# A change to a kernel

A Trainium2 kernel in Tile. Each change is traced through the code before it is run; then its result is given, and at the end why.

## The inputs

From the reference program:

~~~python
D_MODEL = 1024
BATCH = 1
SEQ = 512
DEPTH = 2
GRID_W = 64
D_GROUP = 256
N_GROUPS = 4
D_MIX = N_GROUPS * D_GROUP
HEAD_DIM = 64
CONV_A_WIDTH = 31
CONV_B_WIDTH = 3
SWA_Q_HEADS = D_GROUP // HEAD_DIM
SWA_KV_HEADS = 2
SWA_WINDOW = 128
SWA_BLOCK = 128
NA_HEADS = D_GROUP // HEAD_DIM
NA_KH_MAX = 8
NA_KW = 16
ROPE_THETA = 10000.0
EPS = 1e-6
NEG_INF = -1e30
SPLIT_SIZES = (
    D_GROUP, D_GROUP, D_GROUP,
    D_GROUP, D_GROUP, D_GROUP, D_GROUP,
    SWA_Q_HEADS * HEAD_DIM, SWA_KV_HEADS * HEAD_DIM,
    SWA_KV_HEADS * HEAD_DIM, D_GROUP,
    NA_HEADS * HEAD_DIM, NA_HEADS * HEAD_DIM,
    NA_HEADS * HEAD_DIM, D_GROUP,
)
D_IN = sum(SPLIT_SIZES)
POOL_GROUPS = 4
POOL_GROUP_DIM = D_MODEL // 16
POOL_WIDTH = POOL_GROUPS * POOL_GROUP_DIM
POOL_WINDOWS = (2, 4, 8, 16)
MLA_HEADS = 8
MLA_NOPE_DIM = D_MODEL // 16
MLA_ROPE_DIM = D_MODEL // 32
MLA_V_DIM = D_MODEL // 16
MLA_Q_RANK = 3 * D_MODEL // 8
MLA_KV_RANK = D_MODEL // 4
Q_BLOCK = 128
LRU_HEADS = 4
def setup_inputs(seed=0):
    out = dict(first_inputs(seed))
    for name, value in second_inputs(seed + 1).items():
        if name != "x":
            out[name + "_2"] = value
    return out
def setup_inputs(seed=0):
    import zlib
    import numpy as np
    out = dict(_drawn_inputs(seed))
    spreads = {}
    factors = {'conv_a_b': 4.096,
     'ln_a_g': 3.239,
     'ln_a_b': 8.0,
     'swa_sink': 8.0,
     'na_rpb': 8.0,
     'g_q_2': 8.0,
     'g_kv_2': 6.788,
     'b_lru_a_2': 48.336,
     'b_lru_x_2': 23.309,
     'b_gate_2': 8.0}
    for name, (base, spread) in spreads.items():
        noise = np.random.default_rng([zlib.crc32(name.encode()), seed]).standard_normal(out[name].shape)
        drawn = base * np.exp(spread * noise) if base else spread * noise
        out[name] = __import__('jax').numpy.asarray(drawn.astype(out[name].dtype))
    for name, factor in factors.items():
        out[name] = (out[name] * factor).astype(out[name].dtype)
    return out
~~~

## The kernel

This version passes the check below. Parts that the changes do not touch are left out, as marked.

~~~python
from contextlib import ExitStack
import numpy as np
import concourse.bass as bass
import concourse.tile as tile
from concourse import mybir
from concourse._compat import with_exitstack
F32 = mybir.dt.float32
F32R = mybir.dt.float32r
I32 = mybir.dt.int32
AF = mybir.ActivationFunctionType
ALU = mybir.AluOpType
AX = mybir.AxisListType
PSUM = bass.MemoryType.PSUM
P = 128
S = 512
D = 1024
KD = D // P
DEPTH = 2
EPS = 1e-6
NEG = -1e30
FLOOR = -3.0e38
CH = 1024
WORK = 11
PROBS = 2
RAW, WBUF = 2, 2
AU, AV, AZ, BB, BC, BX, BZ, CQ, CK, CV, CZ, DQ, DK, DV, DZ = 0, 2, 4, 6, 8, 10, 12, 14, 16, 17, 18, 20, 22, 24, 26
SWA_ORDER = (0, 2, 1, 3)
_VECS = [
    ("norm_g", DEPTH, D), ("conv_a_b", DEPTH, 256), ("ln_a_g", DEPTH, 256), ("ln_a_b", DEPTH, 256),
    ("final_norm_g", 1, D), ("g_mix_2", DEPTH, D), ("pool_scale_2", DEPTH, 256), ("g_q_2", DEPTH, 384),
    ("g_kv_2", DEPTH, 256), ("conv_b_2", DEPTH, 256), ("b_lru_a_2", DEPTH, 256), ("b_lru_x_2", DEPTH, 256),
    ("lru_lambda_2", DEPTH, 256), ("b_gate_2", DEPTH, 3072), ("g_ffn_2", DEPTH, D), ("g_final_2", 1, D),
]
_CONVS = [("conv_a_w", DEPTH, 31), ("conv_b_w", DEPTH, 3), ("conv_w_2", DEPTH, 4)]
HEADED = ("w_pool_grp_2", "w_lru_a_2", "w_lru_x_2")
VCOL = {}
# ... lines 37 to 43 left out
NVEC = _n
@with_exitstack
def two_blocks(ctx: ExitStack, tc: tile.TileContext, g: dict):
    nc = tc.nc
    V, A, G, T = nc.vector, nc.scalar, nc.gpsimd, nc.tensor
    cst = ctx.enter_context(tc.tile_pool(name="cst", bufs=1))
    wp = ctx.enter_context(tc.tile_pool(name="wp", bufs=1))
    ap_ = ctx.enter_context(tc.tile_pool(name="act", bufs=1))
    ps = ctx.enter_context(tc.tile_pool(name="ps", bufs=1, space=PSUM))
    cnt = [0]
    def uniq(n):
        cnt[0] += 1
        return f"{n}_{cnt[0]}"
    def work(n="w", shape=(P, S), dt=F32):
        return ap_.tile(list(shape), dt, tag="work", name=uniq(n), bufs=WORK)
    def gate(n="g", shape=(P, S), dt=F32):
        return ap_.tile(list(shape), dt, tag="gate", name=uniq(n), bufs=16)
    def hl(n="hl", dt=F32R):
        return ap_.tile([P, S], dt, tag="hl", name=uniq(n), bufs=32)
    def small(n="s", dt=F32):
        return ap_.tile([P, 8], dt, tag="small", name=uniq(n), bufs=24)
    def mmps(n="mm"):
        return ps.tile([P, S], F32, tag="mm", name=uniq(n), bufs=3)
    def auxps(n="aux"):
        return ps.tile([P, S], F32, tag="aux", name=uniq(n), bufs=1)
    def scps(n="sc"):
        return ps.tile([P, S], F32, tag="sc", name=uniq(n), bufs=2)
    def tps(n="t"):
        return ps.tile([P, S], F32, tag="t", name=uniq(n), bufs=1)
    def ops(n="o"):
        return ps.tile([P, S], F32, tag="o", name=uniq(n), bufs=1)
    x = [ap_.tile([P, S], F32, tag=f"x{k}", name=f"x{k}", bufs=1) for k in range(KD)]
    vec = cst.tile([P, NVEC], F32, name="vec")
    nc.sync.dma_start(out=vec, in_=g["vec"])
    nc.sync.dma_start(out=x[0], in_=g["xT"][0:P, :])
    def col(name, l, c):
        o, w = VCOL[name]
        o += l * w + c
        return vec[:, o : o + 1]
    def const(name, shape):
        t = cst.tile(list(shape), F32, name="c_" + name)
        nc.sync.dma_start(out=t, in_=g[name])
        return t
    ones = cst.tile([P, P], F32, name="ones")
    G.memset(ones, 1.0)
    mean256 = cst.tile([P, P], F32, name="mean256")
    G.memset(mean256, 1.0 / 256)
    ident_r = cst.tile([P, P], F32R, name="ident_r")
    def split(src, hi, lo, scale=None, n=None):
        if scale is None:
            A.activation(hi, src, AF.Copy)
            V.tensor_tensor(lo, src, hi.bitcast(F32), op=ALU.subtract)
        else:
            A.activation(hi, src, AF.Copy, scale=scale)
            V.scalar_tensor_tensor(lo, src, scale, hi.bitcast(F32), op0=ALU.mult, op1=ALU.subtract)
    def split_tile(src, scale=None, n="h"):
        hi, lo = hl(n + "h"), hl(n + "l")
        split(src, hi, lo, scale)
        return hi, lo
    def weights(dram, kk, m):
        n = kk * m
        raw = wp.tile([P, CH], F32, tag="raw", name=uniq("raw"), bufs=RAW)
        nc.sync.dma_start(out=raw[:, :n], in_=dram)
        hi = wp.tile([P, CH], F32R, tag="whi", name=uniq("whi"), bufs=WBUF)
        lo = wp.tile([P, CH], F32R, tag="wlo", name=uniq("wlo"), bufs=WBUF)
        split(raw[:, :n], hi[:, :n], lo[:, :n])
        h = hi[:, :n].rearrange("p (k m) -> p k m", k=kk)
        l = lo[:, :n].rearrange("p (k m) -> p k m", k=kk)
        return h, l
    def mm3(out, terms):
        n = len(terms)
        for i, ((wh, wl), (xh, xl)) in enumerate(terms):
            T.matmul(out, lhsT=wh, rhs=xh, start=(i == 0), stop=False)
            T.matmul(out, lhsT=wh, rhs=xl, start=False, stop=False)
            T.matmul(out, lhsT=wl, rhs=xh, start=False, stop=(i == n - 1))
    def gemm(dram, xs, out=None, w=None):
        kk = len(xs)
        h, l = w or weights(dram, kk, P)
        out = mmps() if out is None else out
        mm3(out, [((h[:, k, :], l[:, k, :]), xs[k]) for k in range(kk)])
        return out
    def token_sums(parts, blocks=4):
        p = auxps("ss")
        for i, t in enumerate(parts):
            T.matmul(p[:, : blocks * P], lhsT=ones, rhs=t[:, : blocks * P], start=(i == 0), stop=(i == len(parts) - 1))
        ss, junk = small("ss"), work("pick")
        for b in range(blocks):
            V.tensor_tensor_reduce(out=junk[:, b * P : (b + 1) * P], in0=p[:, b * P : (b + 1) * P], in1=ident, scale=1.0,
                                   scalar=0.0, op0=ALU.mult, op1=ALU.add, accum_out=ss[:, b : b + 1])
        return ss[:, :blocks]
    def mean_eps(ss, n):
        v = small("v")[:, : ss.shape[1]]
        V.tensor_scalar(v, ss, 1.0 / n, EPS, op0=ALU.mult, op1=ALU.add)
        return v
    def rsqrt(v):
        y, t = small("y")[:, : v.shape[1]], small("t")[:, : v.shape[1]]
        V.tensor_scalar(y.bitcast(I32), v.bitcast(I32), 1, None, op0=ALU.arith_shift_right)
        V.tensor_scalar(y.bitcast(I32), y.bitcast(I32), -1.0, float(0x5F3759DF), op0=ALU.mult, op1=ALU.add)
        for _ in range(3):
            V.tensor_tensor(t, y, y, op=ALU.mult)
            V.scalar_tensor_tensor(t, t, -0.5, v, op0=ALU.mult, op1=ALU.mult)
            V.scalar_tensor_tensor(y, t, 1.5, y, op0=ALU.add, op1=ALU.mult)
        return y
    def spread(y, n="rstd"):
# ... lines 148 to 150 left out
        V.tensor_tensor(yl, y, yh.bitcast(F32), op=ALU.subtract)
# ... lines 152 to 156 left out
        r = ap_.tile([P, S], F32, tag="rstd", name=uniq(n), bufs=3)
        A.activation(r[:, : blocks * P], p[:, : blocks * P], AF.Copy)
        return r
    def rstd_of(parts, n, blocks=4):
        return spread(rsqrt(mean_eps(token_sums(parts, blocks), n)))
    class SumSq:
        def __init__(self, eng=G):
            self.acc, self.last, self.eng = None, None, eng
        def add(self, src, scale=1.0):
            sq = work("sq")[:, : src.shape[1]]
            A.activation(sq, src, AF.Square, scale=scale)
            if self.last is not None:
                if self.acc is None:
                    self.acc = self.last
                else:
                    new = work("sqa")[:, : src.shape[1]]
                    self.eng.tensor_tensor(new, self.acc, self.last, op=ALU.add)
                    self.acc = new
            self.last = sq
        def parts(self, at_once=False):
            if self.acc is None:
                return [self.last]
            if at_once:
                return [self.acc, self.last]
            new = work("sqa")[:, : self.last.shape[1]]
            V.tensor_tensor(new, self.acc, self.last, op=ALU.add)
            return [new]
    def transpose_into(out, in_):
        T.matmul(out, lhsT=in_, rhs=ident, is_transpose=True, start=True, stop=True)
    def rope(t, pm, cos, sin, out):
        rot = auxps("rot")
        T.matmul(rot, lhsT=pm, rhs=t, start=True, stop=True)
        a, b = work("ra"), work("rb")
        V.tensor_tensor(a, t, cos, op=ALU.mult)
        V.tensor_tensor(b, rot, sin, op=ALU.mult)
        V.tensor_tensor(out, a, b, op=ALU.add)
    class Probs:
        def __init__(self, keys):
            self.keys = keys
            self.off = [0]
            for b0, b1 in keys:
                self.off.append(self.off[-1] + (b1 - b0) * P)
        def rows(self, i):
            return self.p[:, self.off[i] : self.off[i + 1]]
        def block(self, i, b):
            o = self.off[i] + (b - self.keys[i][0]) * P
            return self.p[:, o : o + P]
        def softmax(self, score, mask_of, scale, sinks=None, norm=A):
            self.p = ap_.tile([P, 10 * P], F32, tag="prob", name=uniq("p"), bufs=PROBS)
            m, sm = small("m")[:, :4], small("sm")[:, :4]
            for i, (b0, b1) in enumerate(self.keys):
                sc = scps()
                n = (b1 - b0) * P
                score(sc[:, :n], i, b0, b1)
                V.tensor_tensor_reduce(out=self.rows(i), in0=sc[:, :n], in1=mask_of(i), scale=1.0, scalar=FLOOR,
                                       op0=ALU.add, op1=ALU.max, accum_out=m[:, i : i + 1])
                if i == 1:
                    yield
            nm = small("nm")[:, :4]
            if sinks is None:
                V.tensor_scalar(nm, m, -scale, None, op0=ALU.mult)
            else:
                V.tensor_scalar(nm, m, -scale, sinks[1], op0=ALU.mult, op1=ALU.min)
            yield
            for i in range(4):
                A.activation(self.rows(i), self.rows(i), AF.Exp, bias=nm[:, i : i + 1], scale=scale,
                             accum_out=sm[:, i : i + 1])
            if sinks is not None:
                es = small("es")[:, :4]
                A.activation(es, nm, AF.Exp, bias=sinks[0])
                V.tensor_tensor(sm, sm, es, op=ALU.add)
            rs = small("rs")[:, :4]
            V.reciprocal(rs, sm)
            for i in range(4):
                if norm is A:
                    A.activation(self.rows(i), self.rows(i), AF.Copy, scale=rs[:, i : i + 1])
                else:
                    V.tensor_scalar(self.rows(i), self.rows(i), rs[:, i : i + 1], None, op0=ALU.mult)
            yield
    def pv_blocks(pr, v, out):
        for i, (b0, b1) in enumerate(pr.keys):
            n = (b1 - b0) * P
            pt = tps()
            for b in range(b0, b1):
                transpose_into(pt[:, (b - b0) * P : (b - b0 + 1) * P], pr.block(i, b))
            pts = ap_.tile([P, S], F32, tag="pth", name=uniq("pt"), bufs=2)
            A.activation(pts[:, :n], pt[:, :n], AF.Copy)
            for b in range(b0, b1):
                T.matmul(out[:, i * P : (i + 1) * P], lhsT=v(b), rhs=pts[:, (b - b0) * P : (b - b0 + 1) * P],
                         start=(b == b0), stop=(b == b1 - 1))
            if i % 2:
                yield
    def pv_band(pr, v, out):
        for b in range(4):
            q0, q1 = max(b - 1, 0), min(b + 2, 4)
            w = (q1 - q0) * P
            pt = tps()
            for i in range(q0, q1):
                transpose_into(pt[:, (i - q0) * P : (i - q0 + 1) * P], pr.block(i, b))
            hi = ap_.tile([P, S], F32R, tag="pth", name=uniq("pth"), bufs=2)
            lo = ap_.tile([P, S], F32R, tag="ptl", name=uniq("ptl"), bufs=2)
            split(pt[:, :w], hi[:, :w], lo[:, :w])
            vv = v(b)
            seen = q1 if b in (0, 3) else b + 1
            T.matmul(out[:, q0 * P : seen * P], lhsT=vv, rhs=hi[:, : (seen - q0) * P], start=(b == 0), stop=False)
            if seen < q1:
                T.matmul(out[:, seen * P : q1 * P], lhsT=vv, rhs=hi[:, (seen - q0) * P : w], start=False, stop=False)
            T.matmul(out[:, q0 * P : q1 * P], lhsT=vv, rhs=lo[:, :w], start=False, stop=(b == 3))
            if b % 2:
                yield
    def gated(z_ps, R):
        z = work("z")
        V.tensor_tensor(z, z_ps, R, op=ALU.mult)
        t = work("tz")
        A.activation(t, z, AF.Tanh, scale=0.5)
        zz = work("zz")
        V.scalar_tensor_tensor(zz, t, 1.0, z, op0=ALU.add, op1=ALU.mult)
        return zz
    def scaled(p, R, n="e", alloc=work):
        t = alloc(n)
        V.tensor_tensor(t, p, R, op=ALU.mult)
        return t
    first_w = weights(g["w_in"][0, CQ], KD, P)
    for k in range(1, KD):
        nc.sync.dma_start(out=x[k], in_=g["xT"][k * P : (k + 1) * P, :])
# ... lines 282 to 287 left out
    hvec = cst.tile([P, NVEC], F32, name="hvec")
    V.tensor_scalar(hvec, vec, 0.5, None, op0=ALU.mult)
    def hcol(name, l, c):
        o, w = VCOL[name]
        o += l * w + c
        return hvec[:, o : o + 1]
    A.activation(ident_r, ident, AF.Copy)
    R = rstd_of(sq.parts(), D)
    class Side:
        def __init__(self, pieces):
            self.pieces, self.got = dict(pieces), {}
            self.order = [n for n, _ in pieces]
        def __getitem__(self, name):
            if name not in self.got:
                self.got[name] = self.pieces[name]()
            return self.got[name]
        def beside(self, main, steps, taps=(), per=0):
            taps = iter(taps)
            done = 0
            for n, _ in enumerate(main):
                while done < len(self.order) and done * steps <= n * len(self.order):
                    self[self.order[done]]
                    done += 1
                for _ in range(per):
                    next(taps, lambda: None)()
            for name in self.order:
                self[name]
    for l in range(DEPTH):
        def proj(c):
            return gemm(g["w_in"][l, c], xs)
        y = [None] * 8
        def finish_y(c, src):
            y[c] = split_tile(src, None, "y")
        def values(t, alloc, n):
            tp = tps()
            for b in range(4):
                transpose_into(tp[:, b * P : (b + 1) * P], t[:, b * P : (b + 1) * P])
            tp = tp.rearrange("p (b w) -> p b w", b=4)
            out = []
            for j in range(2):
                v = alloc(n)
                vv = v.rearrange("p (b w) -> p b w", b=4)
                split(tp[:, :, 64 * j : 64 * j + 64], vv[:, :, :64], vv[:, :, 64:])
                out.append(v)
            return out
        def queries(t, alloc, n):
            out = []
            for j in range(2):
                q = alloc(n)
                a, b = slice(64 * j, 64 * j + 64), slice(64 - 64 * j, 128 - 64 * j)
                split(t[a], q[a], q[b])
                out.append(q)
            return out
        def keys(t, alloc, n):
            kh = alloc(n)
            A.activation(kh, t, AF.Copy)
            out = [kh]
            for j in range(2):
                k = alloc(n)
                a, b = slice(64 * j, 64 * j + 64), slice(64 - 64 * j, 128 - 64 * j)
                V.tensor_tensor(k[a], t[a], kh[a].bitcast(F32), op=ALU.subtract)
                A.activation(k[b], t[a], AF.Copy)
                out.append(k)
            return out
        def band(i):
            return max(i - 1, 0), min(i + 2, 4)
        band_keys = [band(i) for i in range(4)]
        def scores(q, k, j):
            a = slice(64 * j, 64 * j + 64)
            def f(out, i, b0, b1):
                qi, bs = slice(i * P, (i + 1) * P), slice(b0 * P, b1 * P)
                T.matmul(out, lhsT=q[j][a, qi], rhs=k[0][a, bs], start=True, stop=False)
                T.matmul(out, lhsT=q[j][:, qi], rhs=k[1 + j][:, bs], start=False, stop=True)
            return f
        def swa_m(i):
            b0, b1 = band(i)
            return swa_mask[:, (b0 - i + 1) * P : (b1 - i + 1) * P]
        def halves(o, dst, rows):
            u = work("oh")
            A.activation(u[rows], o[64:], AF.Copy)
            V.tensor_tensor(dst[rows], o[:64], u[rows], op=ALU.add)
        def g32(n):
            return gate(n, dt=F32R)
        ts = [scaled(gemm(g["w_in"][l, CQ + c], xs, w=first_w if l + c == 0 else None), R, "cq") for c in range(2)]
        cos, sin = hl("cos", F32), hl("sin", F32)
        nc.sync.dma_start(out=cos, in_=g["cos64"])
        nc.sync.dma_start(out=sin, in_=g["sin64"])
        if l == 0:
            pm64 = const("pm64", (P, P))
            swa_mask = const("swa_mask", (P, 3 * P))
            sink = cst.tile([P, 2 * 4], F32, name="sink")
            nc.sync.dma_start(out=sink, in_=g["sink"].to_broadcast([P, 8]))
            nsink = cst.tile([P, 2 * 4], F32, name="nsink")
            V.tensor_scalar(nsink, sink, -1.0, None, op0=ALU.mult)
        cq = []
        for c in range(2):
            t, r = ts[c], work("cqr")
            rope(t, pm64, cos, sin, r)
            cq.append(queries(r, hl, "cqx"))
        t = scaled(proj(CK), R, "ck")
        r = work("ckr")
        rope(t, pm64, cos, sin, r)
        ck = keys(r, hl, "ckx")
        cv = values(scaled(proj(CV), R, "cv"), hl, "cvx")
        hc, taps = [], []
        def tap(acc, pad, c, k):
            V.scalar_tensor_tensor(acc, pad[:, k : k + S], hcol("conv_a_w", l, c * 31 + k), acc,
                                   op0=ALU.mult, op1=ALU.add)
        for c in range(2):
            v = scaled(proj(AV + c), R, "av")
            t = work("avt")
            A.activation(t, v, AF.Tanh, scale=0.5)
            u = scaled(proj(AU + c), R, "au")
            pad = ap_.tile([P, S + 30], F32, tag="pad", name=uniq("pad"), bufs=3)
            G.memset(pad[:, :15], 0.0)
            G.memset(pad[:, S + 15 :], 0.0)
            V.scalar_tensor_tensor(pad[:, 15 : S + 15], t, 1.0, u, op0=ALU.add, op1=ALU.mult)
            acc = ap_.tile([P, S], F32, tag="hc", name=uniq("hc"), bufs=2)
            V.tensor_scalar(acc, pad[:, 0:S], hcol("conv_a_w", l, c * 31), col("conv_a_b", l, c),
                            op0=ALU.mult, op1=ALU.add)
            for k in range(1, 31):
                taps.append(lambda acc=acc, pad=pad, c=c, k=k: tap(acc, pad, c, k))
            hc.append(acc)
        def swa(side):
            for c in range(2):
                ot = work("oc")
                for j in range(2):
                    h = 4 * l + SWA_ORDER[2 * c + j]
                    pr = Probs(band_keys)
                    yield from pr.softmax(scores(cq[c], ck, j), swa_m, 0.125, (sink[:, h : h + 1], nsink[:, h : h + 1]))
                    o = ops()
                    yield from pv_band(pr, lambda b: cv[j][:, b * P : (b + 1) * P], o)
                    halves(o, ot, slice(64 * j, 64 * j + 64))
                V.tensor_tensor(ot, ot, side["zc", c], op=ALU.mult)
                finish_y(4 + c, ot)
        def scaled_tiles(p, n):
            t = work(n)
            V.tensor_tensor(t.rearrange("p (j r c) -> p r j c", j=4, r=8), p.rearrange("p (r j c) -> p r j c", j=4, r=8),
                            R.rearrange("p (r j c) -> p r j c", j=4, r=8), op=ALU.mult)
            return t
        def na(side):
            for c in range(2):
                ot = work("od")
                for j in range(2):
                    mid, ends = side["bias", c][j]
                    pr = Probs(band_keys)
                    yield from pr.softmax(scores(side["dq", c], side["dk", c], j),
                                          lambda i: ends[:, :256] if i == 0 else ends[:, 256:] if i == 3 else mid[:, :384], 1.0)
                    o = ops()
                    dv = side["dv", c]
                    yield from pv_band(pr, lambda b: dv[j][:, b * P : (b + 1) * P], o)
                    halves(o, ot, slice(64 * j, 64 * j + 64))
                yt = work("yd")
                V.tensor_tensor(yt.rearrange("p (r j c) -> p r j c", j=4, r=8), ot.rearrange("p (j r c) -> p r j c", j=4, r=8),
                                side["zd", c].rearrange("p (r j c) -> p r j c", j=4, r=8), op=ALU.mult)
                finish_y(6 + c, yt)
        def biases(c):
            out = []
            for h in (2 * c, 2 * c + 1):
                mid, ends = gate("bmid"), gate("bends")
                nc.sync.dma_start(out=mid[:, :384], in_=g["rpb"][l, h, :, :384])
                nc.sync.dma_start(out=ends, in_=g["rpb"][l, h, :, 384:])
                out.append((mid, ends))
            return out
        def scaled_keys(c):
            t = scaled_tiles(proj(DK + c), "dkr")
            A.activation(t, t, AF.Copy, scale=0.125)
            return keys(t, g32, "dk")
        def conv_b(c):
            xb = scaled(proj(BX + c), R, "bx")
            cb = scaled(proj(BC + c), R, "bc")
            pad = ap_.tile([P, S + 30], F32, tag="pad", name=uniq("padb"), bufs=3)
            G.memset(pad[:, :1], 0.0)
            G.memset(pad[:, S + 1 : S + 2], 0.0)
            V.tensor_tensor(pad[:, 1 : S + 1], cb, xb, op=ALU.mult)
            return pad
        def gate_b(c):
            pad = side["xb", c]
            acc = work("convb")
            V.tensor_scalar(acc, pad[:, 0:S], col("conv_b_w", l, c * 3), None, op0=ALU.mult)
            for k in range(1, 3):
                V.scalar_tensor_tensor(acc, pad[:, k : k + S], col("conv_b_w", l, c * 3 + k), acc,
                                       op0=ALU.mult, op1=ALU.add)
            bg = scaled(proj(BB + c), R, "bb")
            V.tensor_tensor(bg, acc, bg, op=ALU.mult)
            return bg
        def finish_b(c):
            zz = gated(proj(BZ + c), R)
            V.tensor_tensor(zz, side["hb", c], zz, op=ALU.mult)
            finish_y(2 + c, zz)
        def layer_norm():
# ... lines 479 to 481 left out
            for c in range(2):
                T.matmul(mu, lhsT=mean256, rhs=hc[c], start=(c == 0), stop=(c == 1))
            ssq = SumSq()
            for c in range(2):
                V.tensor_tensor(hc[c], hc[c], mu, op=ALU.subtract)
                ssq.add(hc[c])
            rl = rstd_of(ssq.parts(), 256)
            for c in range(2):
                V.tensor_tensor(hc[c], hc[c], rl, op=ALU.mult)
                t = work("lnt")
                A.activation(t, hc[c], AF.Tanh, bias=hcol("ln_a_b", l, c), scale=hcol("ln_a_g", l, c))
                V.tensor_scalar(hc[c], hc[c], hcol("ln_a_g", l, c), hcol("ln_a_b", l, c), op0=ALU.mult, op1=ALU.add)
                V.scalar_tensor_tensor(hc[c], t, 1.0, hc[c], op0=ALU.add, op1=ALU.mult)
        def finish_a(c):
            side["ln", 0]
            zz = gated(proj(AZ + c), R)
            V.tensor_tensor(zz, hc[c], zz, op=ALU.mult)
            finish_y(c, zz)
        made = {
            "zc": lambda c: gated(proj(CZ + c), R),
            "bias": biases,
            "dq": lambda c: queries(scaled_tiles(proj(DQ + c), "dq"), g32, "dq"),
            "dk": scaled_keys,
            "dv": lambda c: values(scaled_tiles(proj(DV + c), "dv"), g32, "dv"),
            "zd": lambda c: gated(proj(DZ + c), R),
            "xb": conv_b, "hb": gate_b, "yb": finish_b, "ya": finish_a, "ln": lambda c: layer_norm(),
        }
        order = ["zc0", "bias0", "dq0", "zc1", "dk0", "dv0", "xb0", "hb0", "yb0", "zd0", "bias1", "dq1", "dk1", "dv1", "ln0",
                 "xb1", "hb1", "zd1", "yb1", "ya0", "ya1"]
        side = Side([((n[:-1], int(n[-1])), lambda n=n: made[n[:-1]](int(n[-1]))) for n in order])
        taps = iter(taps)
        def attention():
            yield from swa(side)
            yield from na(side)
        side.beside(attention(), 8 * 5, taps, 2)
        sq = SumSq()
        last = l == DEPTH - 1
        sqf = SumSq() if last else None
        nxs = []
        for m in range(KD):
# ... lines 522 to 524 left out
            if last:
                V.tensor_scalar(x[m], x[m], col("final_norm_g", 0, m), None, op0=ALU.mult)
                sqf.add(x[m])
                nxs.append(split_tile(x[m], col("g_mix_2", 0, m), "x"))
            else:
                nxs.append(split_tile(x[m], col("norm_g", l + 1, m), "x"))
        xs = nxs
        v1 = mean_eps(token_sums(sq.parts()), D)
        if not last:
            R = spread(rsqrt(v1))
        else:
# ... lines 536 to 538 left out
            R = spread(rsqrt(v2))
# ... lines 540 to 544 left out
    o, w = VCOL["lru_lambda_2"]
    lam = vec[:, o : o + DEPTH * w]
    nl = DEPTH * w
    sp4 = cst.tile([P, nl], F32, name="sp4")
    t0, t1, t2, t3 = (cst.tile([P, nl], F32, name=f"spt{i}") for i in range(4))
    A.activation(t0, lam, AF.Abs)
    A.activation(t0, t0, AF.Exp, scale=-1.0)
    V.tensor_scalar(t1, t0, 2.0, None, op0=ALU.add)
    V.reciprocal(t1, t1)
    V.tensor_tensor(t1, t0, t1, op=ALU.mult)
    V.tensor_tensor(t2, t1, t1, op=ALU.mult)
    V.memset(t3, 1.0 / 19)
    for k in range(17, 0, -2):
        V.tensor_tensor(t3, t3, t2, op=ALU.mult)
        V.tensor_scalar(t3, t3, 1.0 / k, None, op0=ALU.add)
    V.tensor_tensor(t3, t3, t1, op=ALU.mult)
    V.tensor_scalar(t0, lam, -1.0, 0.0, op0=ALU.mult, op1=ALU.max)
    V.scalar_tensor_tensor(sp4, t3, 2.0, t0, op0=ALU.mult, op1=ALU.add)
    V.tensor_scalar(sp4, sp4, 4.0, None, op0=ALU.mult)
    invc = cst.tile([P, 2, 16], F32, name="invc")
    nc.sync.dma_start(out=invc, in_=g["invc"])
    for l in range(DEPTH):
        bdt = cst.tile([P, 6, P], F32, tag="bd", name=uniq("bd"), bufs=1)
        nc.sync.dma_start(out=bdt, in_=g["bd"][l])
        bd = {(n, c): bdt[:, 2 * i + c, :] for i, n in enumerate(HEADED) for c in range(2)}
        def proj(c):
            return gemm(g["w_in_2"][l, c], xs)
# ... lines 572 to 584 left out
            ql.append(split_tile(t, col("g_q_2", l, c), "q"))
        Rq = rstd_of(sqq.parts(), 384)
        ckv = []
        for c in range(2):
            V.tensor_tensor(kl[c], kl[c], Rk, op=ALU.mult)
            ckv.append(split_tile(kl[c], col("g_kv_2", l, c), "c"))
        kr = scaled(proj(7), R, "kr")
        krr = work("krr")
        rope(kr, pm32, cos, sin, krr)
        v = [ap_.tile([P, S], F32, tag="hc", name=uniq("v"), bufs=2) if tt < 2 else hl("v", F32) for tt in range(4)]
        def values():
            vh, vl = weights(g["w_v"][l], 2, S)
            for tt in range(4):
                ts = slice(tt * P, (tt + 1) * P)
                p = mmps("vps")
                mm3(p, [((ckv[k][0][:, ts], ckv[k][1][:, ts]), (vh[:, k, :], vl[:, k, :])) for k in range(2)])
                A.activation(v[tt], p, AF.Copy)
        q, kt, qr = {}, {}, {}
        def qk(c):
            for j in range(2):
                q[2 * c + j], kt[2 * c + j] = gate("q"), gate("k")
            if c % 2 == 0:
                t = scaled(gemm(g["w_q"][l, 4 + c // 2], ql), Rq, "qr")
                qr[c // 2] = work("qrr")
                rope(t, pm32, cos, sin, qr[c // 2])
            for j in range(2):
                r0 = 64 * (c % 2) + 32 * j
                V.tensor_copy(q[2 * c + j][64:96], qr[c // 2][r0 : r0 + 32])
            p = gemm(g["w_q"][l, c], ql)
            for j in range(2):
                V.tensor_tensor(q[2 * c + j][0:64], p[64 * j : 64 * j + 64], Rq[64 * j : 64 * j + 64], op=ALU.mult)
            p = gemm(g["w_k"][l, c], ckv)
            for j in range(2):
                A.activation(kt[2 * c + j][0:64], p[64 * j : 64 * j + 64], AF.Copy)
                A.activation(kt[2 * c + j][64:96], krr[64:96], AF.Copy)
        yo = []
        def mla(c):
            o = ops()
            for h in (2 * c, 2 * c + 1):
                def score(out, i, b0, b1):
                    T.matmul(out, lhsT=q[h][:96, i * P : (i + 1) * P], rhs=kt[h][:96, b0 * P : b1 * P], start=True, stop=True)
                pr = Probs([(0, i + 1) for i in range(4)])
                yield from pr.softmax(score, lambda i: mla_mask[:, (3 - i) * P :], 96 ** -0.5, norm=V)
                yield from pv_blocks(pr, lambda b: v[b][:, 64 * h : 64 * h + 64], o[64 * (h % 2) : 64 * (h % 2) + 64])
            ot = work("ot")
            A.activation(ot, o, AF.Copy)
            yo.append(split_tile(ot, None, "o"))
        ypool = {}
        def pool(c):
            pu = ap_.tile([P, S + 30], F32, tag="pad", name=uniq("padp"), bufs=3)
            G.memset(pu[:, :16], 0.0)
            V.tensor_tensor(pu[:, 16 : S + 16], proj(c), R, op=ALU.mult)
            cur = pu
            mixed = work("mixed")
            w = 1
            wins = (2, 4) if c == 0 else (8, 16)
            while w < wins[1]:
                nxt = ap_.tile([P, S + 30], F32, tag="pad", name=uniq("padd"), bufs=3)
                G.memset(nxt[:, :16], 0.0)
                V.tensor_tensor(nxt[:, 16 : S + 16], cur[:, 16 : S + 16], cur[:, 16 - w : S + 16 - w], op=ALU.add)
                cur = nxt
                w *= 2
                for j in range(2):
                    if w == wins[j]:
                        r0 = 64 * j
                        V.tensor_tensor(mixed[r0 : r0 + 64, 0:16], cur[r0 : r0 + 64, 16:32], invc[r0 : r0 + 64, c, :],
                                        op=ALU.mult)
                        V.tensor_scalar(mixed[r0 : r0 + 64, 16:], cur[r0 : r0 + 64, 32 : S + 16], 1.0 / w, None,
                                        op0=ALU.mult)
            V.tensor_tensor(mixed, mixed, pu[:, 16 : S + 16], op=ALU.subtract)
            p = auxps("pool")
            T.matmul(p, lhsT=bd["w_pool_grp_2", c], rhs=mixed, start=True, stop=True)
            t = work("yp")
            A.activation(t, p, AF.Copy, scale=col("pool_scale_2", l, c))
            ypool[c] = split_tile(t, None, "yp")
        ylru, lru = {}, {}
        def lru_in(c):
            pu = ap_.tile([P, S + 30], F32, tag="pad", name=uniq("padl"), bufs=3)
# ... lines 663 to 681 left out
            a2 = ap_.tile([P, S + 30], F32, tag="pad", name=uniq("a2"), bufs=3)[:, :S]
# ... lines 683 to 685 left out
        def lru_scan():
            for c in range(2):
                a2 = lru[c][1]
                A.activation(a2, a2, AF.Sqrt, scale=0.25)
            for c in range(2):
                a, a2, ti = lru[c]
                V.tensor_tensor(ti, ti, a2, op=ALU.mult)
                V.tensor_tensor_scan(a2, a, ti, 0.0, op0=ALU.mult, op1=ALU.add)
                ylru[c] = split_tile(a2, None, "yl")
        tg1 = {}
        def gate_of(i, m, alloc):
            lg = scaled(proj(10 + 8 * i + m), R, "lg")
            t = alloc("tg")
            A.activation(t, lg, AF.Tanh, bias=hcol("b_gate_2", l, 8 * i + m), scale=0.5)
            return t
        def early_gate(m):
            tg1[m] = gate_of(1, m, gate)
        pieces = [(("pool", c), lambda c=c: pool(c)) for c in range(2)] + [(("lru", c), lambda c=c: lru_in(c)) for c in range(2)]
        pieces += [(("scan", 0), lru_scan)]
        pieces += [(("gate", m), lambda m=m: early_gate(m)) for m in range(KD)]
        side = Side(pieces)
        def heads():
            for c in range(4):
                for i, _ in enumerate(mla(c)):
                    yield
                    if i == 4 and c < 2:
                        qk(c + 2)
                        yield
        side["pool", 0]
        values()
        qk(0)
        side["pool", 1]
        qk(1)
        side.beside(heads(), 42)
        mg = []
        for m in range(KD):
            tg = {0: gate_of(0, m, work), 2: gate_of(2, m, work), 1: tg1[m]}
            h, lo = weights(g["w_br"][l, m], 8, P)
            acc = None
            for i, k0, ops_ in ((0, 0, ypool), (2, 6, ylru), (1, 2, yo)):
                p = mmps("br")
                mm3(p, [((h[:, k0 + k, :], lo[:, k0 + k, :]), ops_[k]) for k in range(len(ops_))])
                t = work("mgt")
                V.scalar_tensor_tensor(t, tg[i], 1.0, p, op0=ALU.add, op1=ALU.mult)
                if acc is None:
                    acc = t
                else:
                    V.tensor_tensor(acc, acc, t, op=ALU.add)
            hi, lo = gate("mh", dt=F32R), gate("ml", dt=F32R)
            split(acc, hi, lo)
            mg.append((hi, lo))
        sq = SumSq()
        hs = []
# ... lines 739 to 744 left out
        V.tensor_tensor(rf, rf, rf, op=ALU.mult)
        Rf2 = spread(rf)
        sq = SumSq()
        nxs = []
        last = l == DEPTH - 1
        for qt in range(4):
            f = []
            for c in range(8):
# ... lines 753 to 755 left out
                V.tensor_tensor(t, t, t, op=ALU.mult)
                hi, lo = gate("fh", dt=F32R), gate("fl", dt=F32R)
                split(t, hi, lo)
                f.append((hi, lo))
            if last and qt == 3:
                break
# ... lines 762 to 769 left out
        if not last:
            xs = nxs
            R = rstd_of(sq.parts(), D)
    H = S // 2
    ws = []
    for m in range(KD):
        raw = wp.tile([P, CH], F32, tag="raw", name=uniq("raw"), bufs=RAW)
        nc.sync.dma_start(out=raw, in_=g["w_ff2_2"][DEPTH - 1, 3, m])
        w = [split_tile(raw[:, S * i : S * i + S], None, "wf") for i in range(2)]
        ws.append([tuple(t[:, P * k : P * k + P] for t in w[i]) for i in range(2) for k in range(4)])
    for hf in range(2):
        ts = slice(hf * H, (hf + 1) * H)
        sq = SumSq()
        ot = []
        for m in range(KD):
            p = mmps("mmh")[:, :H]
            mm3(p, [(ws[m][k], (f[k][0][:, ts], f[k][1][:, ts])) for k in range(KD)])
            xm = x[m][:, ts]
# ... lines 788 to 790 left out
            sq.add(xm)
            A.activation(xm, xm, AF.Copy, scale=col("g_final_2", 0, m))
        R = rstd_of(sq.parts(hf == 1), D, 2)
        for m in range(0, KD, 2):
            ot = work("out")
            for j in range(2):
                (G if m + j in (4, 7) else V).tensor_tensor(ot[:, j * H : j * H + H], x[m + j][:, ts], R[:, :H], op=ALU.mult)
            nc.sync.dma_start(out=g["out"][m * P : (m + 2) * P, ts].rearrange("(j p) t -> p j t", j=2),
                              in_=ot.rearrange("p (j t) -> p j t", j=2))
def _tiled(w, cols=None):
    n, k, e = w.shape
    return w.reshape(n, k // P, P, e // P, P).transpose(0, 3, 2, 1, 4)
def _rope_tables(half, copies):
    pos = np.arange(S, dtype=np.float32)
    d = 2 * half
    inv = (10000.0 ** (-np.arange(0, d, 2, dtype=np.float32).astype(np.float64) / d)).astype(np.float32)
    ang = (pos[:, None] * inv[None, :]).astype(np.float32).astype(np.float64)
    c, s = np.cos(ang).astype(np.float32).T, np.sin(ang).astype(np.float32).T
    return np.tile(c, (2 * copies, 1)), np.tile(s, (2 * copies, 1))
def _rotation(half):
    m = np.zeros((P, P), np.float32)
    for b in range(0, P, 2 * half):
        for i in range(half):
            m[b + half + i, b + i] = -1.0
            m[b + i, b + half + i] = 1.0
    return m
def _constants():
# ... lines 818 to 825 left out
    inv = np.empty((P, 2, 16), np.float32)
    for i, w in enumerate((2, 4, 8, 16)):
        inv[64 * (i % 2) : 64 * (i % 2) + 64, i // 2] = (1.0 / np.minimum(t, w)).astype(np.float32)
    out["invc"] = inv
    return out
def _pack(a):
    cols = []
    for name, l, w in _VECS:
        cols.append(a[name].reshape(l * w // P, P).T)
    for name, l, w in _CONVS:
        cols.append(a[name].reshape(l, w, 2, P).transpose(3, 0, 2, 1).reshape(P, l * 2 * w))
    return np.concatenate(cols, axis=1)
def _layout(a):
# ... lines 839 to 843 left out
    d["w_in"] = _tiled(a["w_in"][:, :, cols])
    rows = np.arange(D)
    rows[512:768] = 512 + np.array(heads)
    d["w_out"] = _tiled(a["w_out"][:, rows, :])
    d["sink"] = a["swa_sink"].reshape(1, 8)
    pad = np.concatenate([a["na_rpb"], np.full((DEPTH, 4, 15, 1), NEG, np.float32)], axis=3)
    qr, qc = np.arange(P)[:, None] // 16, np.arange(P)[:, None] % 16
    rows, cols = [], []
    for j, tiles in ((1, (0, 1, 2)), (0, (0, 1)), (3, (2, 3))):
        key = np.concatenate([np.arange(P) + P * t for t in tiles])[None, :]
        kr, kc = key % P // 16, 16 * (key // P) + key % 16
        c0 = np.clip(16 * j + qc - 8, 0, 48)
        ok = (kc >= c0) & (kc < c0 + 16)
        rows.append(np.broadcast_to(kr - qr + 7, ok.shape))
        cols.append(np.where(ok, np.clip(kc - 16 * j - qc, -15, 15) + 15, 31))
    d["rpb"] = pad[:, :, np.concatenate(rows, axis=1), np.concatenate(cols, axis=1)]
    w = a["w_in_2"]
    d["w_in_2"] = _tiled(np.concatenate([w[..., :896], w[..., 896:928], w[..., 896:928], w[..., 896:928], w[..., 896:928],
                                         w[..., 928:]], axis=2))
    wq = a["w_q_up_2"].reshape(DEPTH, 384, 8, 96)
    d["w_q"] = _tiled(np.concatenate([wq[..., :64].reshape(DEPTH, 384, 512), wq[..., 64:].reshape(DEPTH, 384, 256)], axis=2))
    wk = a["w_kv_up_2"].reshape(DEPTH, 256, 8, 128)
    d["w_k"] = _tiled(wk[..., :64].reshape(DEPTH, 256, 512))
    d["w_v"] = wk[..., 64:].reshape(DEPTH, 2, P, 512).transpose(0, 2, 1, 3)
    d["w_br"] = _tiled(np.concatenate([a["w_pool_proj_2"], a["w_mla_o_2"], a["w_lru_proj_2"]], axis=1))
    d["w_out_2"] = _tiled(a["w_out_2"])
    d["w_ff1_2"] = _tiled(a["w_ff1_2"])
    d["w_ff2_2"] = a["w_ff2_2"].reshape(DEPTH, 4, 8, P, 8, P).transpose(0, 1, 4, 3, 2, 5)
    bd = np.zeros((DEPTH, P, 6, P), np.float32)
    for i, n in enumerate(HEADED):
        for h in range(4):
            r = slice(64 * (h % 2), 64 * (h % 2) + 64)
            bd[:, r, 2 * i + h // 2, r] = a[n][:, h]
    d["bd"] = bd
    d.update(_constants())
    return {n: np.ascontiguousarray(v) for n, v in d.items()}
def kernel(**inputs):
    import concourse.bacc as bacc
    from concourse.bass_utils import run_bass_kernel_spmd
    arrays = _layout({n: np.asarray(v) for n, v in inputs.items()})
    nc = bacc.Bacc("TRN2", target_bir_lowering=False, num_devices=1)
    g = {}
    for n, v in arrays.items():
        g[n] = nc.dram_tensor("in_" + n, v.shape, mybir.dt.from_np(v.dtype), kind="ExternalInput").ap()
    g["out"] = nc.dram_tensor("outT", (D, S), F32, kind="ExternalOutput").ap()
# ... lines 889 to 893 left out
~~~

## The check

Each version is built for the chip and then run in the instruction-level simulator with its race detector on. The run must end, and the outputs must be finite and agree with the reference within bounds. A version can fail by a data race, a semaphore race, a deadlock, NaN or inf, wrong values, a read of memory that it has not written, or a refusal by the build. The simulator fills memory that was never written with NaN and refuses most reads of bytes that still belong to an earlier tile. Tile gives a tile its slot at its first write; tiles of one tag take their slots in the order in which the code first writes them, while other ready work may be reordered; a deadlock over slots is found when the kernel is built. The race detector takes semaphore waits and drains, with what follows from them, as order. Queue order serves between TensorE's matmuls and transposes, except in the row-tile case below; on another engine it does not order a compute instruction's write after an earlier compute instruction's read, whatever the distance. It also counts as data races, when nothing orders them, two engines on one PSUM bank and 32-partition quadrant, reads included; two matmuls from different row tiles of one tiling mode into one bank and quadrant; and two Pool instructions in which different Q7 cores both read or both write the same 16 partitions, the cores being counted from each operand's start partition. A wait on an engine's compute instruction covers its earlier compute instructions. Most reads of SBUF or PSUM bytes last written under another tensor's name are refused, padding included.

## Change 1, to the kernel above

~~~diff
--- before.py
+++ after.py
@@ -20,7 +20,7 @@
 NEG = -1e30
 FLOOR = -3.0e38
 CH = 1024
-WORK = 11
+WORK = 7
 PROBS = 2
 RAW, WBUF = 2, 2
 AU, AV, AZ, BB, BC, BX, BZ, CQ, CK, CV, CZ, DQ, DK, DV, DZ = 0, 2, 4, 6, 8, 10, 12, 14, 16, 17, 18, 20, 22, 24, 26
@@ -59,7 +59,7 @@
     def gate(n="g", shape=(P, S), dt=F32):
         return ap_.tile(list(shape), dt, tag="gate", name=uniq(n), bufs=16)
     def hl(n="hl", dt=F32R):
-        return ap_.tile([P, S], dt, tag="hl", name=uniq(n), bufs=32)
+        return ap_.tile([P, S], dt, tag="hl", name=uniq(n), bufs=31)
     def small(n="s", dt=F32):
         return ap_.tile([P, 8], dt, tag="small", name=uniq(n), bufs=24)
     def mmps(n="mm"):
@@ -233,37 +233,30 @@
                 else:
                     V.tensor_scalar(self.rows(i), self.rows(i), rs[:, i : i + 1], None, op0=ALU.mult)
             yield
-    def pv_blocks(pr, v, out):
-        for i, (b0, b1) in enumerate(pr.keys):
-            n = (b1 - b0) * P
-            pt = tps()
-            for b in range(b0, b1):
-                transpose_into(pt[:, (b - b0) * P : (b - b0 + 1) * P], pr.block(i, b))
-            pts = ap_.tile([P, S], F32, tag="pth", name=uniq("pt"), bufs=2)
-            A.activation(pts[:, :n], pt[:, :n], AF.Copy)
-            for b in range(b0, b1):
-                T.matmul(out[:, i * P : (i + 1) * P], lhsT=v(b), rhs=pts[:, (b - b0) * P : (b - b0 + 1) * P],
-                         start=(b == b0), stop=(b == b1 - 1))
-            if i % 2:
-                yield
-    def pv_band(pr, v, out):
+    def pv(pr, v, out):
+        met = 0
         for b in range(4):
-            q0, q1 = max(b - 1, 0), min(b + 2, 4)
+            qs = [i for i, (b0, b1) in enumerate(pr.keys) if b0 <= b < b1]
+            q0, q1 = qs[0], qs[-1] + 1
             w = (q1 - q0) * P
             pt = tps()
-            for i in range(q0, q1):
+            for i in qs:
                 transpose_into(pt[:, (i - q0) * P : (i - q0 + 1) * P], pr.block(i, b))
             hi = ap_.tile([P, S], F32R, tag="pth", name=uniq("pth"), bufs=2)
             lo = ap_.tile([P, S], F32R, tag="ptl", name=uniq("ptl"), bufs=2)
             split(pt[:, :w], hi[:, :w], lo[:, :w])
-            vv = v(b)
-            seen = q1 if b in (0, 3) else b + 1
-            T.matmul(out[:, q0 * P : seen * P], lhsT=vv, rhs=hi[:, : (seen - q0) * P], start=(b == 0), stop=False)
+            seen = q1 if b == 0 else met
+            T.matmul(out[:, q0 * P : seen * P], lhsT=v(b), rhs=hi[:, : (seen - q0) * P], start=(b == 0), stop=False)
             if seen < q1:
-                T.matmul(out[:, seen * P : q1 * P], lhsT=vv, rhs=hi[:, (seen - q0) * P : w], start=False, stop=False)
-            T.matmul(out[:, q0 * P : q1 * P], lhsT=vv, rhs=lo[:, :w], start=False, stop=(b == 3))
+                T.matmul(out[:, seen * P : q1 * P], lhsT=v(b), rhs=hi[:, (seen - q0) * P : w], start=False, stop=False)
+            T.matmul(out[:, q0 * P : q1 * P], lhsT=v(b), rhs=lo[:, :w], start=False, stop=(b == 3))
+            met = q1
             if b % 2:
                 yield
+    def halves(o, dst, rows):
+        u = work("oh")
+        A.activation(u[rows], o[64:], AF.Copy)
+        V.tensor_tensor(dst[rows], o[:64], u[rows], op=ALU.add)
     def gated(z_ps, R):
         z = work("z")
         V.tensor_tensor(z, z_ps, R, op=ALU.mult)
@@ -362,10 +355,6 @@
         def swa_m(i):
             b0, b1 = band(i)
             return swa_mask[:, (b0 - i + 1) * P : (b1 - i + 1) * P]
-        def halves(o, dst, rows):
-            u = work("oh")
-            A.activation(u[rows], o[64:], AF.Copy)
-            V.tensor_tensor(dst[rows], o[:64], u[rows], op=ALU.add)
         def g32(n):
             return gate(n, dt=F32R)
         ts = [scaled(gemm(g["w_in"][l, CQ + c], xs, w=first_w if l + c == 0 else None), R, "cq") for c in range(2)]
@@ -390,6 +379,7 @@
         ck = keys(r, hl, "ckx")
         cv = values(scaled(proj(CV), R, "cv"), hl, "cvx")
         hc, taps = [], []
+        hcs = ap_.tile([P, 2, S], F32, tag="hc", name=uniq("hc"), bufs=1)
         def tap(acc, pad, c, k):
             V.scalar_tensor_tensor(acc, pad[:, k : k + S], hcol("conv_a_w", l, c * 31 + k), acc,
                                    op0=ALU.mult, op1=ALU.add)
@@ -402,7 +392,7 @@
             G.memset(pad[:, :15], 0.0)
             G.memset(pad[:, S + 15 :], 0.0)
             V.scalar_tensor_tensor(pad[:, 15 : S + 15], t, 1.0, u, op0=ALU.add, op1=ALU.mult)
-            acc = ap_.tile([P, S], F32, tag="hc", name=uniq("hc"), bufs=2)
+            acc = hcs[:, c, :]
             V.tensor_scalar(acc, pad[:, 0:S], hcol("conv_a_w", l, c * 31), col("conv_a_b", l, c),
                             op0=ALU.mult, op1=ALU.add)
             for k in range(1, 31):
@@ -416,7 +406,7 @@
                     pr = Probs(band_keys)
                     yield from pr.softmax(scores(cq[c], ck, j), swa_m, 0.125, (sink[:, h : h + 1], nsink[:, h : h + 1]))
                     o = ops()
-                    yield from pv_band(pr, lambda b: cv[j][:, b * P : (b + 1) * P], o)
+                    yield from pv(pr, lambda b: cv[j][:, b * P : (b + 1) * P], o)
                     halves(o, ot, slice(64 * j, 64 * j + 64))
                 V.tensor_tensor(ot, ot, side["zc", c], op=ALU.mult)
                 finish_y(4 + c, ot)
@@ -435,7 +425,7 @@
                                           lambda i: ends[:, :256] if i == 0 else ends[:, 256:] if i == 3 else mid[:, :384], 1.0)
                     o = ops()
                     dv = side["dv", c]
-                    yield from pv_band(pr, lambda b: dv[j][:, b * P : (b + 1) * P], o)
+                    yield from pv(pr, lambda b: dv[j][:, b * P : (b + 1) * P], o)
                     halves(o, ot, slice(64 * j, 64 * j + 64))
                 yt = work("yd")
                 V.tensor_tensor(yt.rearrange("p (r j c) -> p r j c", j=4, r=8), ot.rearrange("p (j r c) -> p r j c", j=4, r=8),
@@ -591,14 +581,14 @@
         kr = scaled(proj(7), R, "kr")
         krr = work("krr")
         rope(kr, pm32, cos, sin, krr)
-        v = [ap_.tile([P, S], F32, tag="hc", name=uniq("v"), bufs=2) if tt < 2 else hl("v", F32) for tt in range(4)]
+        vv = ap_.tile([P, 8, 4, P], F32R, tag="hc", name=uniq("vv"), bufs=1)
         def values():
             vh, vl = weights(g["w_v"][l], 2, S)
             for tt in range(4):
                 ts = slice(tt * P, (tt + 1) * P)
                 p = mmps("vps")
                 mm3(p, [((ckv[k][0][:, ts], ckv[k][1][:, ts]), (vh[:, k, :], vl[:, k, :])) for k in range(2)])
-                A.activation(v[tt], p, AF.Copy)
+                split(p.rearrange("p (h d) -> p h d", h=8), vv[:, :, tt, :64], vv[:, :, tt, 64:])
         q, kt, qr = {}, {}, {}
         def qk(c):
             for j in range(2):
@@ -619,15 +609,15 @@
                 A.activation(kt[2 * c + j][64:96], krr[64:96], AF.Copy)
         yo = []
         def mla(c):
-            o = ops()
+            ot = work("ot")
             for h in (2 * c, 2 * c + 1):
                 def score(out, i, b0, b1):
                     T.matmul(out, lhsT=q[h][:96, i * P : (i + 1) * P], rhs=kt[h][:96, b0 * P : b1 * P], start=True, stop=True)
                 pr = Probs([(0, i + 1) for i in range(4)])
                 yield from pr.softmax(score, lambda i: mla_mask[:, (3 - i) * P :], 96 ** -0.5, norm=V)
-                yield from pv_blocks(pr, lambda b: v[b][:, 64 * h : 64 * h + 64], o[64 * (h % 2) : 64 * (h % 2) + 64])
-            ot = work("ot")
-            A.activation(ot, o, AF.Copy)
+                o = ops()
+                yield from pv(pr, lambda b: vv[:, h, b, :], o)
+                halves(o, ot, slice(64 * (h % 2), 64 * (h % 2) + 64))
             yo.append(split_tile(ot, None, "o"))
         ypool = {}
         def pool(c):
~~~

### Trace

1. The diff in order.
- `WORK` goes from 11 to 7, and tag `hl` from 32 to 31 bufs.
- `pv_blocks` and `pv_band` become one `pv` (tags `t`, `pth`, `ptl`).
- `halves` moves to the outer scope.
- Tag `hc` goes from two [P,S] tiles to one slot: `hcs` [P,2,S] in block 1 and `vv` [P,8,4,P] F32R in block 2. The value tiles leave `hl`.
- `values` splits V into hi and lo.
- `mla` takes `ops()` per head and writes `ot` through `halves`.

2. Space. The `hc` tag grows from 4096 to max(4096, 8·4·128·4 = 16384), which is +12288 B. `WORK` gives back 8192 and `hl` 2048, so the net growth is +2048 B per partition.
- act: work 14336, gate 32768, hl 63488, small 768, x 16384, rstd 6144, prob 10240, pth and ptl 8192, pad 3·2176 = 6528, hc 16384. Sum 175232.
- wp: 24576, running total 199808.
- cst: NVEC is 154+152 = 306, so vec and hvec take 2·1248. The four 128-wide constants take 2048, pm64 and pm32 1024, swa_mask 1536, the sinks 64, the softplus tiles 160, invc 128, bd 3072 and mla_mask 2048. Sum 12576.
- The total is 212384, against about 208 KiB. It fits by about 400 B on printed names; allocations in left-out lines are not visible.

3. `pv` on band keys (0,2),(0,3),(1,4),(2,4).
- b=0: qs 0..1, q1=2, `seen`=2, start=True over columns 0:256; met=2.
- b=1: q0=0, q1=3, `seen`=2. The first matmul adds on 0:256, the second overwrites fresh 256:384, and lo adds on 0:384.
- b=2: q0=1, q1=4, `seen`=3, and 384:512 is fresh.
- b=3: q0=2, q1=4, `seen`=4, so there is no second matmul.
These are the old slices exactly.

4. `pv` on causal keys (0,i+1).
- b=0: qs 0..3, w=512, start=True over the whole bank, lo adds.
- b=1: q0=1, columns 128:512, `seen`=met=4.
- b=3: q0=3, w=128, stop on the last.
There is one start per bank, and every column is set at b=0. By the Trainium skill's account of `has_written`, a later matmul without the flag adds there. `pr.block(3,3)` is at 6·128+3·128 = 1152, inside 1280.

5. Is the mla value layout right? `p` holds tokens on partitions and head·64+d on columns. The rearrangement gives [128,8,64], and `vv[:, :, tt, :64]` has the same shape. `vv[:, h, b, :]` is 128 contiguous columns, hi then lo. Output rows 0..63 carry hi·p and rows 64..127 lo·p. Both operands are F32R. `halves` adds `o[:64]` to the copied `o[64:]`, placed at the head's rows. For h odd it writes 64:128. `ot` is therefore whole before `split_tile(ot, ...)`.

6. Operand rules in `halves`. VectorE takes one PSUM input (`o[:64]`) and one SBUF input (`u[rows]`), so it has neither two PSUM inputs nor two SBUF inputs in different quadrants. In `split`, `src` is PSUM and `hi` is SBUF, also legal. Reads of one bank by ScalarE and VectorE are serialized by Tile within a tensor.

7. Names and late binding. `lambda b: vv[:, h, b, :]` is consumed inside its own `h` iteration. Block 2's printed code has no other reader of the removed `v` list. `hc.append(acc)` holds views of `hcs`; each half is written by `V.tensor_scalar` before its taps and the `mu` matmul. All four `tt` slices of `vv` are written in `values()`, which precedes the heads.

8. `hc` slot turnover. Layer 1's `hcs` waits for layer 0's last `hc[c]` read in `ya1`. Block 2's `vv` waits for layer 1's `hcs`, and the second `vv` for the first one's last matmul. No holder needs its successor.

9. `hl` at 31. In block 1, xs 16 + cq 4 + ck 3 + cv 2 = 25, and y4, y2, y5 make 31 at the end of swa. Later xs 16 with six y pairs is 28. While nxs is built, y 16 + seven pairs is 30. The pair for m=7 needs `x[7]`, hence all gemms on y finished, so the 32nd tile finds y slots free. Block 2 loses two value tiles against one slot, so demand there relaxes by one.

10. `work` at 7, block 1. Pieces come at n = ceil(40k/21). At n=6, ot, zc0, z, tz, zz make 5. At n=16 (yb0), ot, zc1, hb0 and three of `gated` make 6. At n=35 (yb1), od, zd1, hb1 and three make 6. In the last layer's mix, two SumSq objects hold 4, plus sq and sqa make 6. All fit.

11. `work` in block 2. Does the earlier `ot` close a cycle? Its first write now comes after head 0, just after `qk(2)`. Pieces are at ceil(42k/13): lru0 at n=7, lru1 at 10, scan at 13. At n=10 the code-order holders are krr, qr[1], ot, and apparently `a` and `ti` of lru 0, which is 5. `lru_in(1)` may want three more, which makes 8. After it, `oh` for head 1 again makes 8.

12. Are krr and qr[1] really stuck? Their last readers are in `qk(3)`. It has odd c, so no rope and no work tile. It needs `gate` tiles, whose q and kt fill exactly 16 slots, plus mm banks and weights. None waits on a later work tile, so it can be issued ahead once ready. That leaves ot, a0, ti0 plus three = 6, then ot, a0, ti0, a1, ti1, oh = 6. The scan of lru 0 cannot free a0 early, since its `hl` pair follows yo's pair, but that is not needed. The `lru_in` lines are partly left out, so its exact count is not settled.

13. The rest of block 2. In code order `mg` holds at most tg2, acc, mgt = 3, and the early gates use one `lg`. PSUM is 3+1+2+1+1 = 8 banks. `pv` yields twice per head, so the 42 steps stand. The `o` slot is taken per head and freed by `halves`, whose `oh` tile is covered in step 12.

14. Weighing. Arithmetic, layout and accumulation flags all hold, and precision in mla no longer rests on a plain fp32 product. No unordered access appears. The riskiest point is the work pool with `ot` live across `lru_in(1)`; `if c % 2 == 0:` in `qk` closes it, because `qk(3)` then needs no work tile and can release krr and qr[1]. Next is the margin of about 400 B of space. The forecast is a pass, with slot deadlock as the main alternative.

Verdict before the run: it passes the check (chance of passing: 77 in 100).

### Result

The version deadlocked.

~~~text
DeadlockException: Deadlock detected!
Tile padp_2336_10672 (needed by I-10673, InstMemset from kernel.py::625) is waiting for a slot of tag 'pad' of pool 'act' (bufs=3); all of that tag's slots are held by padd_2302_10544, padd_2303_10549, padp_2296_10509.
Tile ol_1537_6498 (needed by I-6500, InstTensorTensor from kernel.py::95) is waiting for a slot of tag 'hl' of pool 'act' (bufs=31); all of that tag's slots are held by oh_1325_5733, oh_1402_6001, oh_1469_6249, oh_1536_6497, ol_1326_5734, ol_1403_6002, ol_1470_6250, xh_1007_4423, xh_1017_4468, xh_1027_4513, xh_1037_4558, xh_1047_4603, xh_1057_4648, xh_1067_4693, xh_999_4382, xl_1000_4383, xl_1008_4424, xl_1018_4469, xl_1028_4514, xl_1038_4559, xl_1048_4604, xl_1058_4649, xl_1068_4694, ylh_1337_5769, ylh_1339_5775, yll_1338_5770, yll_1340_5776, yph_1177_5203, yph_1219_5372, ypl_1178_5204, ypl_1 [cut]
Tile whi_1585_6733 (needed by I-6735, InstActivation from kernel.py::94) is waiting for a slot of tag 'whi' of pool 'wp' (bufs=2); all of that tag's slots are held by whi_1551_6573, whi_1574_6688.
Tile br_1576_6692 (needed by I-6693, InstMatmult from kernel.py::116) is waiting for a slot of tag 'mm' of pool 'ps' (bufs=3); all of that tag's slots are held by br_1557_6596, mm_1564_6622, mm_1570_6657.
Tile raw_1596_6801 (needed by I-6802, InstDMACopy from kernel.py::106) is waiting for a slot of tag 'raw' of pool 'wp' (bufs=2); all of that tag's slots are held by raw_1584_6731, raw_1590_6766.
If the tiles on a line above must be live at the same time, raise bufs= for their tag or give some of them another tag.
  line 879, in kernel: with tile.TileContext(nc) as tc:
~~~

## Trying a fix

Tag `hl` is one tile short. Its line lists 31 holders: 16 `xh`/`xl`, 4 `ylh`/`yll`, 4 `oh`, 3 `ol`, 4 `yph`/`ypl` (the last name is cut); `ol_1537` is the 32nd. The merge reads all for every `m`: `gate_of(0, m, work)` reads `xs` and `w_br` reads `ypool`, `ylru`, `yo`; with the tiles of each tag first written in code order, the last of these reads wait behind the first `m`, which reads `yo[3]`, so nothing frees before `yo[3]` exists. `bufs=31` set this off; the other tags only queue behind. The same slip is in `ws`: 8·2·2 = 32 `hl` tiles, read again for `hf` 1. With the order of the code kept, a repair must supply one more [P,S] slot at both places. `bufs=32` costs 2048 B against about 400 B left. Tag `ptl` has two such slots, idle after the last `pv` of a layer, so the last `lo` goes there.

~~~diff
--- before.py
+++ after.py
@@ -97,6 +97,7 @@
             A.activation(hi, src, AF.Copy, scale=scale)
             V.scalar_tensor_tensor(lo, src, scale, hi.bitcast(F32), op0=ALU.mult, op1=ALU.subtract)
-    def split_tile(src, scale=None, n="h"):
-        hi, lo = hl(n + "h"), hl(n + "l")
+    def split_tile(src, scale=None, n="h", spare=False):
+        hi = hl(n + "h")
+        lo = ap_.tile([P, S], F32R, tag="ptl", name=uniq(n + "l"), bufs=2) if spare else hl(n + "l")
         split(src, hi, lo, scale)
         return hi, lo
@@ -619,5 +620,5 @@
                 yield from pv(pr, lambda b: vv[:, h, b, :], o)
                 halves(o, ot, slice(64 * (h % 2), 64 * (h % 2) + 64))
-            yo.append(split_tile(ot, None, "o"))
+            yo.append(split_tile(ot, None, "o", c == 3))
         ypool = {}
         def pool(c):
@@ -766,5 +767,5 @@
         raw = wp.tile([P, CH], F32, tag="raw", name=uniq("raw"), bufs=RAW)
         nc.sync.dma_start(out=raw, in_=g["w_ff2_2"][DEPTH - 1, 3, m])
-        w = [split_tile(raw[:, S * i : S * i + S], None, "wf") for i in range(2)]
+        w = [split_tile(raw[:, S * i : S * i + S], None, "wf", m + i == KD) for i in range(2)]
         ws.append([tuple(t[:, P * k : P * k + P] for t in w[i]) for i in range(2) for k in range(4)])
     for hf in range(2):
~~~

Both places now hold 31 `hl` tiles and one `ptl` tile. `yo[3]` leaves `ptl` after the merge, before the next layer's `pv` can start, and nothing takes `ptl` after `ws`. Shape, dtype, values and space are unchanged. The message shows that block 1 and the first heads were scheduled. What remains is the work pool of 7 in the merge, the second layer and the left-out feed-forward lines, where a hidden shortage is possible; a pass is more likely. Chance of passing: 82 in 100.

The patched version passed the check.

The run confirms that the build no longer deadlocks and that the values hold; the patched version was not run on a chip. The patch cures the fault for the check and keeps all of change 1. It gives up one free `ptl` slot from the last head to the end of the merge. By the same reading tag `pth` has idle slots there too, but no run tried it. No run tested the `ws` hunk alone, so its need is counted from the code, not proven. The "must" above is therefore too strong for `ws`: the matmuls of `hf` 1 on `ws[0]` do not read the last `lo`, and if they were ordered ahead of its readers they could free a slot.

## Why change 1 failed

The rule is one of slots: when every slot of its tag is held, a tile gets one only once a holder has had its last use, and tiles of one tag are first written in code order. If each holder's last read depends on the waiting tile, no order of the instructions helps. It follows from the reads in the merge and the code order of its tiles, and the message bears it out.

Before the change, `bufs=32` met the merge's peak with nothing to spare, and the `ws` tiles by the same count.

On a chip. The build stops while the instructions are being ordered, so no program exists and nothing reaches a chip.

The trace in hindsight. Step 9 went wrong: "Block 2 loses two value tiles against one slot, so demand there relaxes by one." It assumed that the two values of `v` in `hl` counted at every peak. They did not. In the passing kernel the count before the last split was 16 + 4 + 4 + 6 + 2 = 32. Head 7's matmuls then released the values, and the fourth `yo` pair took their slots: 32 again. Removing `v` lowers the first figure and leaves the second.

Block 1 was counted tile by tile and block 2 was not. The same count was owed at `w = [split_tile(raw[:, S * i : S * i + S], None, "wf") for i in range(2)]`, which the diff does not touch and which held no `v` tile to give back.

Steps 11, 12 and 14 put the main risk on the `work` tag, which the message never lists. Step 12 also gives a wrong reason for `a0`: `V.tensor_tensor_scan(a2, a, ti, ...)` writes into `a2` from tag `pad` and takes no `hl` tile. The `hl` pair is written only afterwards, from `a2`, so the order of the `hl` tiles does not hold `a0`. Step 14 says too much of precision: `score` in `mla` still multiplies `q[h]` and `kt[h]` as plain fp32, and only the product with the values is split.

To carry over. When a change removes some tiles from a shared tag and lowers its `bufs`, recount every tile live at each peak of that tag. Tiles that were already dead at the peak pay for nothing there.
